# A change to a kernel

A Trainium2 kernel in raw Bass. Each change is traced through the code before it is run; then its result is given, and at the end why.

## The inputs

From the reference program:

~~~python
D_MODEL = 1024
BATCH = 1
SEQ = 512
DEPTH = 1
CONV_CH = D_MODEL
CONV_WIDTH = 31
HEAD_DIM = 64
N_Q_HEADS = D_MODEL // HEAD_DIM
N_KV_HEADS = N_Q_HEADS // 8
GROUP = N_Q_HEADS // N_KV_HEADS
WINDOW = 128
ROT_DIM = HEAD_DIM // 4
ROPE_THETA = 500000.0
W_CONV_COLS = 2 * CONV_CH
W_Q_COLS = N_Q_HEADS * HEAD_DIM
W_KV_COLS = N_KV_HEADS * HEAD_DIM
W_GATE_COLS = 2 * D_MODEL
IN_COLS = W_CONV_COLS + W_Q_COLS + 2 * W_KV_COLS + W_GATE_COLS
N_EXPERTS = 32
TOP_K = 4
D_EXPERT = D_MODEL
SWIGLU_LIMIT = 7.0
SWIGLU_ALPHA = 1.702
EXPERT_BLOCK = 128
RMS_EPS = 1e-5
LN_EPS = 1e-5
kernel_name = "hybrid_conformer_swa_sink_moe_block"
F32 = jnp.float32
_drawn_inputs = setup_inputs
def setup_inputs(seed: int = 0) -> dict:
    key = jax.random.key(seed)
    ks = jax.random.split(key, 20)
    L, D, C, E, F = DEPTH, D_MODEL, CONV_CH, N_EXPERTS, D_EXPERT
    nrm = lambda k, shape, fan: jax.random.normal(k, shape, F32) * (fan ** -0.5)
    x = jax.random.normal(ks[0], (BATCH, SEQ, D), F32)
    positions = jnp.broadcast_to(jnp.arange(SEQ, dtype=jnp.int32), (BATCH, SEQ))
    return {
        "x": x,
        "positions": positions,
        "g_mix_norm": 1.0 + 0.02 * jax.random.normal(ks[1], (L, D), F32),
        "w_in": nrm(ks[2], (L, D, IN_COLS), D),
        "w_dw": nrm(ks[3], (L, CONV_WIDTH, C), CONV_WIDTH),
        "b_dw": 0.01 * jax.random.normal(ks[4], (L, C), F32),
        "g_conv_ln": 1.0 + 0.02 * jax.random.normal(ks[5], (L, C), F32),
        "b_conv_ln": 0.01 * jax.random.normal(ks[6], (L, C), F32),
        "w_conv_out": nrm(ks[7], (L, C, D), C),
        "attn_sinks": 0.5 * jax.random.normal(ks[8], (L, N_Q_HEADS), F32),
        "w_attn_out": nrm(ks[9], (L, N_Q_HEADS * HEAD_DIM, D), N_Q_HEADS * HEAD_DIM),
        "w_out": nrm(ks[10], (L, D, D), D),
        "g_ffn_norm": 1.0 + 0.02 * jax.random.normal(ks[11], (L, D), F32),
        "w_router": nrm(ks[12], (L, D, E), D),
        "b_router": 0.01 * jax.random.normal(ks[13], (L, E), F32),
        "w_mlp1": nrm(ks[14], (L, E, D, 2 * F), D),
        "b_mlp1": 0.01 * jax.random.normal(ks[15], (L, E, 2 * F), F32),
        "w_mlp2": nrm(ks[16], (L, E, F, D), F),
        "b_mlp2": 0.01 * jax.random.normal(ks[17], (L, E, D), F32),
        "g_final": 1.0 + 0.02 * jax.random.normal(ks[18], (D,), F32),
    }
def setup_inputs(seed=0):
    import zlib
    import numpy as np
    out = dict(_drawn_inputs(seed))
    spreads = {}
    factors = {'b_conv_ln': 2.803, 'attn_sinks': 5.901, 'b_mlp1': 8.0, 'b_mlp2': 8.0, 'g_final': 2.906}
    for name, (base, spread) in spreads.items():
        noise = np.random.default_rng([zlib.crc32(name.encode()), seed]).standard_normal(out[name].shape)
        drawn = base * np.exp(spread * noise) if base else spread * noise
        out[name] = __import__('jax').numpy.asarray(drawn.astype(out[name].dtype))
    for name, factor in factors.items():
        out[name] = (out[name] * factor).astype(out[name].dtype)
    return out
~~~

## The kernel

This version passes the check below. Parts that the changes do not touch are left out, as marked.

~~~python
from contextlib import ExitStack
import numpy as np
import concourse.bass as bass
from concourse import mybir
F32 = mybir.dt.float32
F32R = mybir.dt.float32r
BF16 = mybir.dt.bfloat16
I32 = mybir.dt.int32
ALU = mybir.AluOpType
ACT = mybir.ActivationFunctionType
AX = mybir.AxisListType
P = 128
D = 1024
SEQ = 512
TT = SEQ // P
KB = D // P
TAPS = 31
HALO = TAPS - 1
CW = SEQ + HALO
HEADS = 16
KV = 2
HD = 64
WIN = 128
SCALE = HD ** -0.5
EPS = 1e-5
E = 32
TOPK = 4
CAP = 96
G = 32
NG = CAP // G
K_EACH = 6
FC = 256
LIMIT = 7.0
ALPHA = 1.702
MORE = (SEQ * TOPK) // CAP
NSLOT = 4
LIST = 3
I_MEAN, I_VAR = 10, 12
NU = 16
C_CONV, C_Q, C_KV, C_GATE, C_COUT, C_AOUT, C_WOUT, N_CHUNK = 0, 16, 24, 28, 44, 52, 60, 68
SKIP = 27
def used(n):
    return n + 1 if isinstance(n, int) and n < SKIP else n
def loads(n):
    return n // NSLOT + 1 - (n > SKIP and n % NSLOT == SKIP % NSLOT)
def upper(t, n):
    return (t.hi_early if n < C_COUT else t.hi_late)[(used(n) - 1) % 2]
K_ID, K_MEAN, K_ONE, K_ROT, K_MASK = 0, 128, 256, 384, 512
K_FREQ = K_MASK + 512
K_HALFPI = K_FREQ + 1
K_PAD = K_HALFPI + 1
K_ROW = K_PAD + NG
K_P = K_ROW + NG
K_E = K_P + 1
K_W = K_E + E
B_TRI, B_ONE, B_SLOT = 0, 128, 256
HOT = NG * P + CAP
B_TOK = B_SLOT + HOT
B_W = B_TOK + TT * 3
V_DW, V_BDW, V_GLN, V_BLN, V_GMIX, V_BR = 0, 248, 256, 264, 272, 280
V_W = 281
TWO_PI = 2.0 * np.pi
PI_A = 6.28125
PI_B = float(np.floor((TWO_PI - PI_A) * 2**20) / 2**20)
PI_C = float(TWO_PI - PI_A - PI_B)
ROUND = 1.5 * 2.0**23
MASKED = -1e30
UNROUTED = 4096.0
NOWHERE = 1024.0
# ... lines 70 to 72 left out
    def __init__(self, eng, sem):
        self.eng, self.sem, self.n = eng, sem, 0
    def add(self, ins):
        ins.then_inc(self.sem, 1)
        self.n += 1
    def sync(self, back=0, base=0):
        self.eng.wait_ge(self.sem, base + self.n - back)
    def link(self, ins, base=0):
        self.add(ins)
        self.sync(0, base)
def at(ap3, i):
    return ap3[:, bass.ds(i, 1), :].rearrange("p a n -> p (a n)")
def halves(ap, n):
    return ap.rearrange("p (a n) -> p a n", n=n)
def rotated(t, j):
    return t.kT[:, j, WIN:] if j < KV else t.qT[:, j - KV, :]
def heads_of(ap, u):
    hp, blk = (u // 8) * 4 + (u % 2) * 2, (u // 2) % 4
    return ap[:, hp:hp + 2, blk * WIN:(blk + 1) * WIN]
def dense_half(nc, t):
    bank = t.bank
    ident = t.kf[:, K_ID:K_ID + P]
    eps = t.eps[:, 0:1]
    with nc.Block() as block:
        @block.sync
        def _(sp):
# ... lines 99 to 103 left out
            with sp.Fori(1, C_KV // NSLOT) as r:
                for s in range(NSLOT):
                    sp.wait_ge(t.s_prod, (r - 1) * NSLOT + s + 1)
                    sp.dma_start(t.wring[:, s, :], t.d_dense[bass.ds(r * NSLOT + s, 1)].rearrange("a p n -> (a p) n")).then_inc(t.s_w[s], 16)
            for n in range(C_KV, C_GATE + NSLOT):
                if n != SKIP:
                    if n - NSLOT != SKIP:
                        sp.wait_ge(t.s_prod, used(n - NSLOT))
                    sp.dma_start(t.wring[:, n % NSLOT, :], t.d_dense[n]).then_inc(t.s_w[n % NSLOT], 16)
            with sp.Fori(C_GATE // NSLOT + 1, N_CHUNK // NSLOT) as r:
                for s in range(NSLOT):
                    sp.wait_ge(t.s_prod, (r - 1) * NSLOT + s)
                    sp.dma_start(t.wring[:, s, :], t.d_dense[bass.ds(r * NSLOT + s, 1)].rearrange("a p n -> (a p) n")).then_inc(t.s_w[s], 16)
            sp.wait_ge(t.s_prod, used(C_WOUT - 1))
            sp.dma_start(t.h[:, :, :], t.d_x.rearrange("(a p) d -> p a d", p=P)).then_inc(t.s_x, 16)
            sp.wait_ge(t.s_merge, 2 * KB)
            for k in range(KB - 2):
                sp.dma_start(t.w1[:, k, :], t.d_w1[0, k * P:(k + 1) * P, :]).then_inc(t.s_w1[k], 16)
            for j in range(4):
                sp.dma_start(t.w2[:, j, :, :], t.d_w2[0, j * FC:(j + 1) * FC, :].rearrange("(a p) n -> p a n", p=P)).then_inc(t.s_w2[j], 16)
            sp.wait_ge(t.s_prod, used(N_CHUNK - 1))
            for k in range(KB - 2, KB):
                sp.dma_start(t.w1[:, k, :], t.d_w1[0, k * P:(k + 1) * P, :]).then_inc(t.s_w1[k], 16)
# ... lines 127 to 131 left out
        def _(pool):
# ... lines 133 to 135 left out
            def zero_rows():
                pool.wait_ge(t.s_rope, 2)
                pool.memset(t.zrow[:, :], 0.0).then_inc(t.s_zero, 1)
                pool.wait_ge(t.s_zero, 4)
                pool.dma_start(t.d_acc[SEQ:SEQ + P, :], t.zrow[:, :]).then_inc(t.s_scat, 48)
            def weight_rest(slot, hi, count):
                pool.wait_ge(t.s_whi, count)
                pool.tensor_tensor(t.wlo[:, slot, :], t.wring[:, slot, :], hi.bitcast(F32), ALU.subtract).then_inc(t.s_wlo, 1)
            def rest(x, hi, lo, k, count):
                pool.wait_ge(t.s_hi, count)
                pool.tensor_tensor(lo[:, k, :], x[:, k, :], hi[:, k, :].bitcast(F32), ALU.subtract).then_inc(t.s_lo, 1)
            for n in range(2):
                weight_rest(n, upper(t, n), n + 1)
# ... lines 149 to 179 left out
        def _(act):
# ... lines 181 to 184 left out
            act.dma_start(t.wr[:, :], t.d_wr).then_inc(t.s_const, 16)
            def weight_upper(slot, hi, loaded):
                act.wait_ge(t.s_w[slot], loaded)
                act.activation(hi, t.wring[:, slot, :], ACT.Copy).then_inc(t.s_whi, 1)
# ... lines 189 to 202 left out
            with act.Fori(0, C_Q // NSLOT) as r:
                for s in range(NSLOT):
                    act.wait_ge(t.s_prod, r * 4 + s + 1)
                    if s % 2 == 0:
                        act.activation(t.cT[:, bass.ds(r * 2 + s // 2, 1), HALO:CW].rearrange("p a n -> p (a n)"), bank[s][:, :], ACT.Copy).then_inc(t.s_evac, 1)
# ... lines 208 to 210 left out
            with act.Fori(0, KB // NSLOT) as r:
                for s in range(NSLOT):
                    act.wait_ge(t.s_prod, r * 4 + s + C_Q + 1)
                    act.activation(at(t.qT, r * 4 + s), bank[s][:, :], ACT.Copy).then_inc(t.s_evac, 1)
                    weight_upper((s + 2) % 4, upper(t, s), (r + C_Q // 4 + (s + 2) // 4) * 16 + 16)
            for n, out in ((C_KV, t.kT[:, 0, WIN:]), (C_KV + 1, t.kT[:, 1, WIN:]), (C_KV + 2, t.vT[:, :])):
                act.wait_ge(t.s_prod, n + 1)
                act.activation(out, bank[n % NSLOT][:, :], ACT.Copy).then_inc(t.s_evac, 1)
                m = n + 2 if n + 2 < SKIP else n + 3
                weight_upper(m % NSLOT, upper(t, m), 16 * loads(m))
            for n in range(C_GATE, C_COUT):
                i = n - C_GATE
                act.wait_ge(t.s_prod, used(n))
                if i >= KB:
                    act.wait_ge(t.s_gated, i - KB + 1)
# ... lines 226 to 244 left out
            def exponentials(u):
                act.wait_ge(t.s_max, u + 1)
                for x in range(4):
                    act.activation(t.sm[:, u % 2, x, :], t.sm[:, u % 2, x, :], ACT.Exp, bias=t.negm[:, u, x:x + 1],
                                   scale=SCALE, accum_out=t.rsum[:, u, x:x + 1]).then_inc(t.s_exp, 1)
                act.activation(t.esink[:, u, :], t.esink[:, u, :], ACT.Exp).then_inc(t.s_exp, 1)
            exponentials(0)
            for k in range(KB):
                act.wait_ge(t.s_ln, k + 1)
                act.activation(t.cv_hi[:, k, :], t.cv[:, k, :], ACT.Copy).then_inc(t.s_hi, 1)
            act.wait_ge(t.s_rot, KB + KV)
            act.wait_ge(t.s_scat, 48)
            weight_upper(C_COUT % NSLOT, upper(t, C_COUT), 16 * loads(C_COUT))
            exponentials(1)
            for u in range(NU):
                act.wait_ge(t.s_pt, 2 * u + 2)
                if u:
                    act.wait_ge(t.s_pv, u)
                act.activation(t.pT[:, 0, :, :], halves(bank[4][:, :], P), ACT.Copy).then_inc(t.s_ept0, 1)
                act.wait_ge(t.s_pv, u + 1)
                act.activation(heads_of(t.o_hi, u), halves(bank[6][:, 0:2 * WIN], WIN), ACT.Copy).then_inc(t.s_eo, 1)
                if u + 2 < NU:
                    exponentials(u + 2)
                if u % 2 == 0:
                    n = C_COUT + u // 2 + 1
                    if u:
                        act.wait_ge(t.s_prod, used(n - 2))
                    weight_upper(n % NSLOT, upper(t, n), 16 * loads(n))
            n = C_AOUT + 1
            act.wait_ge(t.s_prod, used(n - 2))
            weight_upper(n % NSLOT, upper(t, n), 16 * loads(n))
            act.wait_ge(t.s_pt, 2 * NU)
            act.dma_start(t.gffn[:, :], t.d_gffn.partition_broadcast(P)).then_inc(t.s_late, 16)
            act.dma_start(t.b2[:, :], t.d_b2).then_inc(t.s_late, 16)
            act.dma_start(t.b1all[:, :], t.d_b1).then_inc(t.s_late, 16)
            for n in range(C_AOUT + 2, N_CHUNK):
                act.wait_ge(t.s_prod, used(n - 2))
                weight_upper(n % NSLOT, upper(t, n), 16 * loads(n))
                k = n - C_AOUT - 2
                if k < KB:
                    act.wait_ge(t.s_merge, KB + k + 1)
                    act.activation(t.mix_hi[:, k, :], t.mix[:, k, :], ACT.Copy).then_inc(t.s_hi, 1)
            act.activation(t.nv1[:, 0:1], t.eps[:, 0:1], ACT.Sqrt).then_inc(t.s_root, 1)
# ... lines 288 to 301 left out
        def _(pe):
            def parts(out, lhs_hi, lhs_lo, rhs_hi, rhs_lo, start, stop):
                for i, (a, b) in enumerate(((lhs_hi, rhs_hi), (lhs_lo, rhs_hi), (lhs_hi, rhs_lo))):
                    mm = pe.matmul(out, a, b, start=start and i == 0, stop=stop and i == 2)
                return mm
            def product(out, s, hi, count, rhs_hi, rhs_lo, ks=range(KB), ready=False):
                pe.wait_ge(t.s_wlo, count)
                for k in ks:
                    if ready:
                        pe.wait_ge(t.s_lo, k + 1)
                    mm = parts(out, hi[:, k * P:(k + 1) * P], t.wlo[:, s, k * P:(k + 1) * P], rhs_hi[:, k, :], rhs_lo[:, k, :], k == 0, k == KB - 1)
                if KB - 1 in ks:
                    mm.then_inc(t.s_prod, 1)
            def scores(u):
                hp, blk, kv = (u // 8) * 4 + (u % 2) * 2, (u // 2) % 4, u // 8
                if u < 2:
                    pe.wait_ge(t.s_evac, used(C_COUT - 3) if u == 0 else used(C_COUT - 1))
                    pe.wait_ge(t.s_rot, KV + 2 if u == 0 else KV + KB)
                    pe.wait_ge(t.s_zero, 3)
                if u >= 2:
                    pe.wait_ge(t.s_masked, 2 * (u - 1))
                for x in range(2):
                    for half in range(2):
                        rows = slice(half * HD, half * HD + HD)
                        mm = pe.matmul(bank[2 * (u % 2) + half][:, x * 2 * WIN:(x + 1) * 2 * WIN], t.qT[rows, hp + x, blk * WIN:(blk + 1) * WIN],
                                       t.kT[rows, kv, blk * WIN:(blk + 2) * WIN], start=True, stop=True)
                mm.then_inc(t.s_score, 1)
# ... lines 329 to 342 left out
            for n in range(C_GATE, C_COUT):
# ... lines 344 to 363 left out
                if i >= I_MEAN:
                    for j in range(2 * (i - I_MEAN), min(2 * (i - I_MEAN) + 2, KB + KV)):
                        if j >= 2:
                            pe.wait_ge(t.s_rot, j - 1)
                        else:
                            pe.wait_ge(t.s_v, 1)
                        pe.matmul(bank[4 + j % 2][:, :], t.kf[:, K_ROT:K_ROT + P], rotated(t, j), start=True, stop=True).then_inc(t.s_swap, 1)
            def turn_probs(u):
                pe.wait_ge(t.s_prob, u + 1)
                for kt in (1, 0):
                    if u:
                        pe.wait_ge((t.s_ept0, t.s_ept1)[kt], u)
                    for x in range(4):
                        mm = pe.transpose(bank[4 + kt][:, x * P:(x + 1) * P], t.sm[:, u % 2, x, kt * P:(kt + 1) * P], ident)
                    mm.then_inc(t.s_pt, 1)
            def values(u):
                blk, kv = (u // 2) % 4, u // 8
                pe.wait_ge(t.s_ept0, u + 1)
                pe.wait_ge(t.s_ept1, u + 1)
                if u:
                    pe.wait_ge(t.s_olo, u)
                for half in range(2):
                    for kt in range(2):
                        mm = pe.matmul(bank[6][half * HD:(half + 1) * HD, 0:2 * WIN], t.v[:, blk + kt, kv * HD:(kv + 1) * HD],
                                       t.pT[:, kt, 2 * half:2 * half + 2, :], start=(kt == 0), stop=(kt == 1))
                mm.then_inc(t.s_pv, 1)
            scores(1)
            for u in range(NU):
                if u + 2 < NU:
                    scores(u + 2)
                turn_probs(u)
                n = C_COUT + u // 2
                if u == 0:
                    values(0)
                if u < 2:
                    pe.wait_ge(t.s_lo, KB + 4 * u + 4)
                elif u % 2 == 0:
                    pe.wait_ge(t.s_merge, u // 2)
                product(bank[7][:, :], n % NSLOT, upper(t, n), used(n), t.cv_hi, t.cv_lo, ks=range(u % 2 * 4, u % 2 * 4 + 4))
                if u:
                    values(u)
            pe.wait_ge(t.s_masked, 2 * NU)
            pe.wait_ge(t.s_olo, NU)
            for n in range(C_AOUT, C_WOUT):
                if n >= C_AOUT + NSLOT:
                    pe.wait_ge(t.s_merge, KB + n - C_AOUT - NSLOT + 1)
                product(bank[n % NSLOT][:, :], n % NSLOT, upper(t, n), used(n), t.o_hi, t.o_lo)
            pe.wait_ge(t.s_merge, 2 * KB)
            for k in range(KB):
                n = C_WOUT + k
                pe.wait_ge(t.s_wlo, used(n))
                pe.wait_ge(t.s_lo, 2 * KB + k + 1)
                for j in range(TT):
                    for c in range(2):
# ... lines 418 to 420 left out
                    if k == KB - 1 and j < TT - 1:
                        mm.then_inc(t.s_rows, 1)
                mm.then_inc(t.s_prod, 1)
            for j in range(TT):
                pe.wait_ge(t.s_u2, j + 1)
# ... lines 426 to 437 left out
            for k in range(KB):
                for j in range(TT):
                    mm = pe.matmul(bank[4][E * j:E * (j + 1), 0:P], t.wr[:, k * E:(k + 1) * E], t.u2T[:, k, j * P:(j + 1) * P],
                                   start=(k == 0), stop=(k == KB - 1))
            mm.then_inc(t.s_route, 1)
            pe.wait_ge(t.s_lt, 1)
            pe.transpose(bank[5][:, 0:P], t.lT[:, :], ident).then_inc(t.s_route, 1)
            pe.wait_ge(t.s_sel, 1)
            selb = t.selb[:, :, :]
            pe.matmul(halves(bank[6][:, 0:TT * E], E), t.kb[:, B_TRI:B_TRI + P], selb, start=True, stop=False)
            for j in range(TT - 1):
                for i in range(j + 1, TT):
                    mm = pe.matmul(bank[6][:, i * E:(i + 1) * E], t.kb[:, B_ONE:B_ONE + P], t.selb[:, j, :], start=False, stop=(j == TT - 2))
            mm.then_inc(t.s_route, 1)
            for j in range(TT):
                mm = pe.matmul(bank[7][:, 0:E], t.kb[:, B_ONE:B_ONE + P], t.selb[:, j, :], start=(j == 0), stop=(j == TT - 1))
            mm.then_inc(t.s_route, 1)
            pe.wait_ge(t.s_gate, 1)
            pe.transpose(bank[5][:, P:2 * P], t.gate[:, :, :].rearrange("p a n -> p (a n)"), ident).then_inc(t.s_route, 1)
            pe.wait_ge(t.s_list, 1)
            for c in range(LIST):
                mm = pe.matmul(bank[7][0:1, c * P:(c + 1) * P], t.listcol[:, c:c + 1], ident, start=True, stop=True)
            mm.then_inc(t.s_listrow, 1)
            pe.wait_ge(t.s_diag, 1)
            pe.matmul(bank[4][:, 0:P], t.kf[:, K_ONE:K_ONE + P], t.diag[:, :], start=True, stop=True).then_inc(t.s_first, 1)
        @block.vector
        def _(dve):
            step = Chain(dve, t.s_dve)
            dve.memset(t.eps[:, :], EPS).then_inc(t.s_eps, 1)
# ... lines 467 to 491 left out
                def tap(k):
                    return t.cT[:, bass.ds(i, 1), k:k + SEQ].rearrange("p a n -> p (a n)")
                def weight(k):
                    return t.chan[:, bass.ds(i * TAPS + V_DW + k, 1)]
# ... lines 496 to 526 left out
            def masked(u):
# ... lines 528 to 530 left out
                if u == 0:
                    dve.wait_ge(t.s_prod, used(C_COUT - 1))
                if u >= 2:
                    dve.wait_ge(t.s_pt, 2 * (u - 1))
# ... lines 535 to 543 left out
            def output_rest(u):
                dve.wait_ge(t.s_eo, u + 1)
                dve.tensor_tensor(heads_of(t.o_lo, u), halves(bank[6][:, 0:2 * WIN], WIN), heads_of(t.o_hi, u).bitcast(F32), ALU.subtract).then_inc(t.s_olo, 1)
            def gate_conv(k):
                dve.wait_ge(t.s_prod, used(C_COUT + k))
                dve.tensor_tensor(t.mix[:, k, :], bank[7][:, :], t.gates[:, k, :], ALU.mult).then_inc(t.s_merge, 1)
            def probabilities(u):
                dve.wait_ge(t.s_exp, 5 * (u + 1))
                step.link(dve.tensor_tensor(t.rsum[:, u, :], t.rsum[:, u, :], t.esink[:, u, :], ALU.add))
                step.link(dve.reciprocal(t.rsum[:, u, :], t.rsum[:, u, :]))
                for x in range(4):
                    step.add(dve.tensor_scalar(t.sm[:, u % 2, x, :], t.sm[:, u % 2, x, :], t.rsum[:, u, x:x + 1], None, ALU.mult))
                step.sync()
                dve.sem_inc(t.s_prob, 1)
            def silu(k):
                dve.wait_ge(t.s_lna, k + 1)
                dve.tensor_tensor(t.cv[:, k, :], t.cv[:, k, :], t.xT[:, k, :], ALU.mult).then_inc(t.s_ln, 1)
# ... lines 561 to 567 left out
            for u in range(NU):
                dve.wait_ge(t.s_pt, 2 * u + 1)
                if u:
                    dve.wait_ge(t.s_pv, u)
                dve.tensor_copy(t.pT[:, 1, :, :], halves(bank[5][:, :], P)).then_inc(t.s_ept1, 1)
                if u + 2 < NU:
                    masked(u + 2)
                if u + 1 < NU:
                    probabilities(u + 1)
                output_rest(u)
                if u % 2:
                    gate_conv(u // 2)
            dve.wait_ge(t.s_merge, KB)
            for k in range(KB):
                dve.wait_ge(t.s_prod, used(C_AOUT + k))
                step.link(dve.tensor_tensor(t.odd[:, :], bank[(C_AOUT + k) % NSLOT][:, :], t.gates[:, KB + k, :], ALU.mult))
                dve.tensor_tensor(t.mix[:, k, :], t.mix[:, k, :], t.odd[:, :], ALU.add).then_inc(t.s_merge, 1)
                dve.wait_ge(t.s_merge, KB + k + 1)
            dve.wait_ge(t.s_x, 16)
            def residual(j):
                if j < TT - 1:
                    dve.wait_ge(t.s_rows, j + 1)
                else:
                    dve.wait_ge(t.s_prod, used(N_CHUNK - 1))
                for c in range(2):
                    dve.tensor_tensor(t.h[:, j, c * SEQ:(c + 1) * SEQ], t.h[:, j, c * SEQ:(c + 1) * SEQ], bank[2 * j + c][:, :], ALU.add).then_inc(t.s_h, 1)
            def normed(j):
                dve.wait_ge(t.s_root, 4 + j)
                step.link(dve.reciprocal(t.ss[:, j:j + 1], t.ss[:, j:j + 1]))
                dve.scalar_tensor_tensor(t.u2[:, j, :], t.h[:, j, :], t.ss[:, j:j + 1], t.gffn[:, :], ALU.mult, ALU.mult).then_inc(t.s_u2, 1)
            dve.wait_ge(t.s_late, 48)
            for j in range(TT):
                residual(j)
# ... lines 601 to 605 left out
            for j in range(TT):
                dve.wait_ge(t.s_ut, 2 * j + 2)
                dve.tensor_copy(t.u2T[:, 4:8, j * P:(j + 1) * P], halves(bank[2 * (j % 2) + 1][:, :], P)).then_inc(t.s_eut1, 1)
            dve.wait_ge(t.s_route, 1)
            dve.tensor_scalar(t.lT[:, :], bank[4][:, 0:P], t.chan[:, V_BR:V_BR + 1], None, ALU.add).then_inc(t.s_lt, 1)
            dve.wait_ge(t.s_route, 2)
            step.link(dve.tensor_copy(t.logits[:, :, :], halves(bank[5][:, 0:P], E)))
            for j in range(TT):
# ... lines 614 to 624 left out
            step.link(dve.tensor_tensor(t.rank[:, :, :], t.rank[:, :, :], t.room[:, :].unsqueeze(2).to_broadcast([P, TT, E]), ALU.is_le))
            step.link(dve.tensor_tensor(t.tie[:, :, :], t.tie[:, :, :], t.rank[:, :, :], ALU.mult))
            step.link(dve.tensor_tensor(t.sel[:, :, :], t.sel[:, :, :], t.tie[:, :, :], ALU.add))
            dve.tensor_copy(t.selb[:, :, :], t.sel[:, :, :]).then_inc(t.s_sel, 1)
            dve.wait_ge(t.s_gexp, TT)
            step.link(dve.tensor_tensor(t.gate[:, :, :], t.gexp[:, :, :], t.sel[:, :, :], ALU.mult))
            step.link(dve.tensor_reduce(t.room[:, :], t.gate[:, :, :], AX.X, ALU.add))
            step.link(dve.reciprocal(t.room[:, :], t.room[:, :]))
            dve.tensor_tensor(t.gate[:, :, :], t.gate[:, :, :], t.room[:, :].unsqueeze(2).to_broadcast([P, TT, E]), ALU.mult).then_inc(t.s_gate, 1)
            dve.wait_ge(t.s_route, 4)
            step.link(dve.tensor_scalar(t.tie[:, :, :], t.sel[:, :, :], -UNROUTED, UNROUTED, ALU.mult, ALU.add))
            step.add(dve.tensor_tensor(t.place[:, :, :], halves(bank[6][:, 0:TT * E], E), t.tie[:, :, :], ALU.add))
            step.link(dve.tensor_copy(t.cnt[:, :], bank[7][:, 0:E]))
            step.link(dve.tensor_scalar(t.more[:, :], t.cnt[:, :], float(CAP), None, ALU.is_gt))
            for m in range(2, -(-SEQ // CAP)):
                step.link(dve.scalar_tensor_tensor(t.more[:, :], t.cnt[:, :], float(CAP * m), t.more[:, :], ALU.is_gt, ALU.add))
            step.link(dve.tensor_tensor_scan(t.run[:, :], t.kf[:, K_ONE:K_ONE + E], t.more[:, :], 0.0, ALU.mult, ALU.add))
            extra, own, before, isx = (t.tmp[:, c:c + 1] for c in range(4))
            pnum = t.kf[:, K_P:K_P + 1]
# ... lines 644 to 665 left out
            step.link(dve.tensor_tensor(own, own, extra, ALU.subtract))
            step.link(dve.tensor_scalar(t.listcol[:, 2:3], own, 0.0, None, ALU.max))
            dve.sem_inc(t.s_list, 1)
            dve.tensor_scalar(t.diag[:, :], ident, extra, None, ALU.mult).then_inc(t.s_diag, 1)
            dve.wait_ge(t.s_listrow, 1)
            step.link(dve.tensor_copy(t.lists[:, :], bank[7][0:1, 0:LIST * P]))
            for j in range(TT):
                step.add(dve.tensor_copy(t.bring[:, j, :, 0:3], t.kb[:, B_TOK + 3 * j:B_TOK + 3 * j + 3].unsqueeze(1).to_broadcast([P, E, 3])))
            dve.wait_ge(t.s_gate, 1)
            dve.wait_ge(t.s_route, 5)
            step.add(dve.tensor_copy(t.gT[:, :], bank[5][:, P:2 * P]))
            step.link(dve.tensor_copy(t.bring[:, :, :, 3], t.gate[:, :, :]))
            dve.sem_inc(t.s_gT, 1)
            step.link(dve.tensor_tensor(t.gate[:, :, :], t.gate[:, :, :], t.bring[:, :, :, 3], ALU.subtract))
            step.link(dve.tensor_copy(t.bring[:, :, :, 4], t.gate[:, :, :]))
            step.link(dve.tensor_tensor(t.gate[:, :, :], t.gate[:, :, :], t.bring[:, :, :, 4], ALU.subtract))
            step.link(dve.tensor_copy(t.bring[:, :, :, 5], t.gate[:, :, :]))
            dve.wait_ge(t.s_first, 1)
            dve.tensor_copy(t.first[:, :], bank[4][:, 0:P]).then_inc(t.s_efirst, 1)
def mixture(nc, t):
    bank = t.bank
    ident = t.kf[:, K_ID:K_ID + P]
    PT, PX, PY = (5, 0, 1), (3, 4), (6, 7)
    PB = (0, 1, 6, 7)
    with nc.Block() as block:
        def expert_of(eng, i):
            return eng.value_load(t.lists[0:1, bass.ds(i, 1)], min_val=0, max_val=E - 1)
        def pair_count(eng):
            return eng.value_load(t.lists[0:1, P:P + 1], min_val=E // 2, max_val=(E + MORE + 1) // 2)
        @block.sync
        def _(sp):
            pairs = pair_count(sp)
            def load_w1(i, e):
                for k in range(KB):
                    sp.wait_ge(t.s_w1used, i * KB + k + 1)
                    sp.dma_start(t.w1[:, k, :], t.d_w1[bass.ds(e, 1), k * P:(k + 1) * P, :].rearrange("a p n -> (a p) n")).then_inc(t.s_w1[k], 16)
            def load_w2(j, e, side):
                sp.dma_start(t.w2p[:, side, j, :, :],
                             t.d_w2[bass.ds(e, 1), j * FC:(j + 1) * FC, :].rearrange("e (a p) n -> p (e a) n", p=P)).then_inc(t.s_w2[j], 16)
# ... lines 705 to 707 left out
            for j in range(TT):
                sp.wait_ge(t.s_acc, TT + j + 1)
                sp.dma_start(t.d_acc[j * P:(j + 1) * P, :], t.h[:, j, :]).then_inc(t.s_accout, 16)
            sp.wait_ge(t.s_accout, 16 * TT)
# ... lines 712 to 726 left out
            def gather():
                pool.indirect_dma_start(out=t.xg[:, :], out_offset=None, in_=t.d_u2, in_offset=bass.IndirectOffsetOnAxis(ap=t.gidx[:, 0:1], axis=0)).then_inc(t.s_gather, 16)
# ... lines 729 to 745 left out
        def _(act):
            n = pair_count(act) * 2
            def turn(i):
                act.wait_ge(t.s_xt, i * 2 + 1)
                act.activation(t.xe[:, 0:4, :], halves(bank[PX[0]][:, 0:4 * CAP], CAP), ACT.Copy).then_inc(t.s_xe, 1)
            turn(0)
            with act.Fori(0, n) as i:
                act.wait_ge(t.s_spread, i + 1)
                act.wait_ge(t.s_hfree, i * NG + NG)
                for half in range(2):
                    act.activation(t.b1[:, half * FC:(half + 1) * FC], bank[PY[half]][:, FC:], ACT.Copy).then_inc(t.s_b1, 1)
                for g in range(NG):
                    act.wait_ge(t.s_glu, i * NG + g + 1)
# ... lines 759 to 768 left out
        def _(pe):
            pairs = pair_count(pe)
            def dispatch(i):
                e = expert_of(pe, i)
                pe.wait_ge(t.s_hot, i + 1)
                for g in range(NG):
                    for j in range(TT):
                        pe.matmul(bank[5][:, 8 * g:8 * g + 6], t.hot[:, j, g * P:(g + 1) * P], t.bring[:, j, bass.ds(e, 1), :].rearrange("p a n -> p (a n)"),
                                  start=(j == 0), stop=(j == TT - 1))
                for j in range(TT):
                    mm = pe.matmul(bank[5][0:CAP, 32:35], t.hot[:, j, NG * P:], t.bring[:, j, bass.ds(e, 1), 0:3].rearrange("p a n -> p (a n)"),
                                   start=(j == 0), stop=(j == TT - 1), tile_position=(0, 0))
                mm.then_inc(t.s_disp, 1)
            def spread_bias(i):
                pe.wait_ge(t.s_pick, i + 1)
                for half in range(2):
                    mm = pe.matmul(bank[PY[half]][:, FC:], t.pick[:, :], t.b1all[:, half * FC:(half + 1) * FC], start=True, stop=True)
                mm.then_inc(t.s_spread, 1)
            def turn(i):
                pe.wait_ge(t.s_gather, i * 16 + 16)
                for c in range(2):
                    for x in range(4):
                        k = 4 * c + x
                        mm = pe.transpose(bank[PX[c]][:, x * CAP:(x + 1) * CAP], t.xg[:, k * P:(k + 1) * P], ident[0:CAP, 0:CAP])
                    mm.then_inc(t.s_xt, 1)
            def up(k, g):
                for c in range(4):
                    cols = t.w1[:, k, :].rearrange("p (a n) -> p a n", a=2)[:, :, c * FC:(c + 1) * FC]
                    mm = pe.matmul(halves(bank[g][c * G:(c + 1) * G, :], FC), t.xe[:, k, g * G:(g + 1) * G], cols,
                                   start=(k == 0), stop=(k == KB - 1), tile_position=(0, c * G))
                return mm
            def turn_act(i, g):
                pe.wait_ge(t.s_a, i * NG + g + 1)
                for x in range(2):
                    mm = pe.transpose(bank[PT[g]][:, x * P:(x + 1) * P], t.a[:, g, x * P:(x + 1) * P], ident)
                mm.then_inc(t.s_at, 1)
# ... lines 805 to 820 left out
            def work(i, groups, side):
# ... lines 822 to 851 left out
                else:
                    pe.wait_ge(t.s_ae, i * NG + 3)
                    pe.sem_inc(t.s_at, 1)
                down(i, 1, last, side)
                if groups == NG:
                    down(i, 2, last, side)
                else:
                    pe.wait_ge(t.s_w2used, i * 4 + 4)
                    pe.sem_inc(t.s_y, 1)
            dispatch(0)
            for c in range(2):
                for j in range(TT):
                    if c:
                        pe.wait_ge(t.s_acc, j + 1)
                    pe.matmul(bank[PB[j]][:, :], t.gT[E * j:E * (j + 1), :], t.b2[E * j:E * (j + 1), c * SEQ:(c + 1) * SEQ],
                              start=True, stop=True, tile_position=(E * j, 0)).then_inc(t.s_bias, 1)
            turn(0)
            pe.wait_ge(t.s_acc, 2 * TT)
            with pe.Fori(0, pairs) as r:
                for side in range(2):
                    i = r * 2 + side
                    pe.wait_ge(t.s_xe, i * 2 + 2)
                    pe.wait_ge(t.s_hfree, i * NG + NG)
                    pe.wait_ge(t.s_ae, i * NG + 1)
                    tokens = pe.value_load(t.lists[0:1, bass.ds(i + 2 * P, 1)], min_val=0, max_val=SEQ)
# ... lines 877 to 881 left out
        def _(dve):
# ... lines 883 to 886 left out
            def find(i, chain, base):
                e = expert_of(dve, i)
                for j in range(TT):
                    ins = dve.tensor_scalar(t.hot[:, j, :], t.kb[:, B_SLOT:B_SLOT + HOT], t.first[:, bass.ds(i, 1)],
                                            t.place[:, j, bass.ds(e, 1)], ALU.add, ALU.is_equal)
                    if j < TT - 1:
                        chain.add(ins)
                chain.sync(0, base)
                ins.then_inc(t.s_hot, 1)
            def slots(i, chain, base):
                dve.wait_ge(t.s_disp, i + 1)
                chain.add(dve.tensor_copy(t.slot[:, :, :], bank[5][:, 0:24].rearrange("p (a n) -> p a n", n=8)[:, :, 0:6]))
                dve.tensor_copy(t.rowf[:, 0:2], bank[5][0:CAP, 32:34]).then_inc(t.s_slots, 1)
                chain.sync(0, base)
                dve.wait_ge(t.s_slots, i + 2)
                q, r, one = (t.slot[:, :, c] for c in range(3))
                chain.add(dve.tensor_tensor(t.rowf[:, 2:3], t.rowf[:, 0:1], t.rowf[:, 1:2], ALU.add))
                chain.add(dve.tensor_tensor(q, q, r, ALU.add))
                chain.link(dve.tensor_tensor(one, one, t.kf[:, K_PAD:K_PAD + NG], ALU.mult), base)
                dve.tensor_scalar(t.gidx[:, :], t.rowf[:, 2:3], 0.25, None, ALU.mult).then_inc(t.s_gidx, 1)
                chain.add(dve.tensor_tensor(q, q, t.kf[:, K_ROW:K_ROW + NG], ALU.add))
                chain.link(dve.tensor_tensor(t.slot[:, :, 3], t.slot[:, :, 3], t.slot[:, :, 4], ALU.add), base)
                chain.link(dve.tensor_tensor(t.srow[:, bass.ds(i * NG, NG)], q, one, ALU.add), base)
                chain.link(dve.tensor_tensor(t.sgate[:, bass.ds(i * NG, NG)], t.slot[:, :, 3], t.slot[:, :, 5], ALU.add), base)
            def pick(i):
                e = expert_of(dve, i)
                dve.tensor_copy(halves(t.pick[:, :], G), t.kf[:, bass.ds(e * 4 + K_ID, 4)].unsqueeze(2).to_broadcast([P, 4, G])).then_inc(t.s_pick, 1)
            def turn(i):
                dve.wait_ge(t.s_xt, i * 2 + 2)
                dve.tensor_copy(t.xe[:, 4:8, :], halves(bank[PX[1]][:, 0:4 * CAP], CAP)).then_inc(t.s_xe, 1)
# ... lines 917 to 929 left out
            def swiglu(i, g):
                dve.wait_ge(t.s_sig, i * NG + g + 1)
                dve.tensor_tensor(t.a[:, g, :], t.a[:, g, :], t.sig[:, g, :], ALU.mult).then_inc(t.s_a, 1)
            def turned(i, g):
                dve.wait_ge(t.s_at, i * NG + g + 1)
                dve.tensor_copy(t.aT[:, g, :, :], halves(bank[PT[g]][:, 0:2 * P], P)).then_inc(t.s_ae, 1)
            pre = Chain(dve, t.s_pre)
            pick(0)
            dve.sem_inc(t.s_slots, 1)
            find(0, pre, 0)
            slots(0, pre, 0)
            for x in range(2 * TT):
                half = t.h[:, x % TT, x // TT * SEQ:(x // TT + 1) * SEQ]
                dve.wait_ge(t.s_bias, x + 1)
                dve.tensor_tensor(half, half, bank[PB[x % len(PB)]][:, :], ALU.add).then_inc(t.s_acc, 1)
            turn(0)
            STEPS = 3 + 8 + 2 * NG
            with dve.Fori(0, n) as i:
                step, base = Chain(dve, t.s_step), i * STEPS
                find(i + 1, step, base)
                slots(i + 1, step, base)
                dve.wait_ge(t.s_spread, i + 1)
                dve.sem_inc(t.s_passed, 1)
                pick(i + 1)
                dve.wait_ge(t.s_scat, i * 48 + 48)
# ... lines 955 to 968 left out
        def _(sp):
            sp.dma_start(t.gfin[:, :], t.d_gfin.partition_broadcast(P)).then_inc(t.s_fin, 16)
            for j in range(TT):
                sp.dma_start(t.h[:, j, :], t.d_acc[j * P:(j + 1) * P, :]).then_inc(t.s_hin[j], 16)
            for j in range(TT):
                sp.wait_ge(t.s_res, j + 1)
                sp.dma_start(t.out[j * P:(j + 1) * P, :], t.u2[:, j, :]).then_inc(t.s_out, 16)
            sp.wait_ge(t.s_out, 16 * TT)
        @block.scalar
        def _(act):
            for j in range(TT):
                act.wait_ge(t.s_hin[j], 16)
                act.activation(t.u2[:, j, :], t.h[:, j, :], ACT.Square, accum_out=t.ss[:, j:j + 1]).then_inc(t.s_fss, 1)
                act.wait_ge(t.s_fss, j + 1)
                act.activation(t.ss[:, j:j + 1], t.ss[:, j:j + 1], ACT.Sqrt, bias=t.eps[:, 0:1], scale=1.0 / D).then_inc(t.s_froot, 1)
        @block.vector
        def _(dve):
            dve.wait_ge(t.s_fin, 16)
            for j in range(TT):
                dve.wait_ge(t.s_froot, j + 1)
                dve.reciprocal(t.ss[:, j:j + 1], t.ss[:, j:j + 1]).then_inc(t.s_frec, 1)
                dve.wait_ge(t.s_frec, j + 1)
                dve.scalar_tensor_tensor(t.u2[:, j, :], t.h[:, j, :], t.ss[:, j:j + 1], t.gfin[:, :], ALU.mult, ALU.mult).then_inc(t.s_res, 1)
def build(nc, io):
    with ExitStack() as ctx:
# ... lines 994 to 1010 left out
        def sb(name, shape, dt=F32):
            return ctx.enter_context(nc.sbuf_tensor(name, shape, dt))
        def rounded(name, shape):
            tensor = sb(name, shape)
            place = nc.sbuf_base - 4 * shape[1]
            return tensor, nc.alloc_sbuf_tensor_at(name + "_r", tuple(shape), F32R, offset=place)
        def sem(name):
            return ctx.enter_context(nc.semaphore(name))
        def sems(name, n):
            return [sem(f"{name}_{i}") for i in range(n)]
        t.d_acc = nc.dram_tensor("acc", (SEQ + P, D), F32, kind="Internal").ap()
        t.d_acc4 = t.d_acc.rearrange("r (c n) -> (r c) n", n=FC)
        t.d_u2 = nc.dram_tensor("u2_rows", (SEQ, D), F32, kind="Internal").ap()
# ... lines 1024 to 1033 left out
        t.cv_hi = t.mix_hi = halves(big_r[:, 12288:16384], SEQ)
        t.cv_lo = halves(big_r[:, 16640:20736], SEQ)
# ... lines 1036 to 1063 left out
        t.gffn, t.b2 = sm[:, 0:1024], sm[:, 1024:2048]
# ... lines 1065 to 1078 left out
        t.lT, t.gT, t.diag, t.first = (sb(x, [P, P]) for x in ("lT", "gT", "diag", "first"))
# ... lines 1080 to 1088 left out
        t.bank = [ctx.enter_context(nc.psum_tensor(f"bank{i}", [P, 512], F32)) for i in range(8)]
# ... lines 1090 to 1096 left out
        t.s_lo = sem("s_lo")
# ... lines 1098 to 1105 left out
        t.s_prod = sem("s_prod")
# ... lines 1107 to 1119 left out
        t.s_late = sem("s_late")
# ... lines 1121 to 1134 left out
        t.s_merge = sem("s_merge")
        t.s_u2 = sem("s_u2")
        t.s_route = sem("s_route")
# ... lines 1138 to 1140 left out
        t.s_gT = sem("s_gT")
        t.s_acc = sem("s_acc")
        t.s_bias = sem("s_bias")
# ... lines 1144 to 1160 left out
        t.s_gather = sem("s_gather")
# ... lines 1162 to 1232 left out
def lay_out(a):
    def blocks(w):
        n = w.shape[1] // P
        return w.reshape(KB, P, n, P).transpose(2, 1, 0, 3).reshape(n, P, KB * P)
    def by_channel(v):
        return v.reshape(KB, P).T
# ... lines 1239 to 1247 left out
    router_bias = np.tile(a["b_router"][0], TT).reshape(P, 1)
# ... lines 1249 to 1251 left out
    return {
# ... lines 1253 to 1257 left out
        "d_b2": np.tile(a["b_mlp2"][0], (TT, 1)), "d_b1": b1,
        "d_w1": a["w_mlp1"][0], "d_w2": a["w_mlp2"][0],
    }
def kernel(**inputs):
    import concourse.bacc as bacc
    from concourse.bass_utils import run_bass_kernel_spmd as run
    arrays = {k: np.ascontiguousarray(v) for k, v in lay_out({k: np.asarray(v) for k, v in inputs.items()}).items()}
    nc = bacc.Bacc("TRN2", target_bir_lowering=False, num_devices=1)
    io = {name: nc.dram_tensor(f"in_{name}", x.shape, mybir.dt.from_np(x.dtype), kind="ExternalInput").ap() for name, x in arrays.items()}
    io["out"] = nc.dram_tensor("out_rows", (SEQ, D), F32, kind="ExternalOutput").ap()
    build(nc, io)
    r = run(nc, [{f"in_{k}": v for k, v in arrays.items()}], core_ids=[0])
    return r.results[0]["out_rows"].reshape(1, SEQ, D)
~~~

## The check

Each version is built for the chip and then run in the instruction-level simulator with its race detector on. The run must end, and the outputs must be finite and agree with the reference within bounds. A version can fail by a data race, a semaphore race, a deadlock, NaN or inf, wrong values, a read of memory that it has not written, or a refusal by the build. The simulator fills memory that was never written with NaN and refuses most reads of bytes that still belong to an earlier tile. The race detector takes semaphore waits and drains, with what follows from them, as order. Queue order serves between TensorE's matmuls and transposes, except in the row-tile case below; on another engine it does not order a compute instruction's write after an earlier compute instruction's read, whatever the distance. It also counts as data races, when nothing orders them, two engines on one PSUM bank and 32-partition quadrant, reads included; two matmuls from different row tiles of one tiling mode into one bank and quadrant; and two Pool instructions in which different Q7 cores both read or both write the same 16 partitions, the cores being counted from each operand's start partition. A wait on an engine's compute instruction covers its earlier compute instructions. Most reads of SBUF or PSUM bytes last written under another tensor's name are refused, padding included.

## Change 1, to the kernel above

~~~diff
--- before.py
+++ after.py
@@ -36,6 +36,7 @@
 NSLOT = 4
 LIST = 3
 I_MEAN, I_VAR = 10, 12
+LAG = 2
 NU = 16
 C_CONV, C_Q, C_KV, C_GATE, C_COUT, C_AOUT, C_WOUT, N_CHUNK = 0, 16, 24, 28, 44, 52, 60, 68
 SKIP = 27
@@ -86,6 +87,12 @@
     return ap.rearrange("p (a n) -> p a n", n=n)
 def rotated(t, j):
     return t.kT[:, j, WIN:] if j < KV else t.qT[:, j - KV, :]
+def bias_part(x):
+    return x % TT, x // TT, (0, 1, 2, 3, 6, 7, 0, 1)[x]
+def gated_bias(pe, t, x):
+    j, c, b = bias_part(x)
+    pe.matmul(t.bank[b][:, :], t.gT[E * j:E * (j + 1), :], t.b2[E * j:E * (j + 1), c * SEQ:(c + 1) * SEQ],
+              start=True, stop=True, tile_position=(E * j, 0)).then_inc(t.s_bias, 1)
 def heads_of(ap, u):
     hp, blk = (u // 8) * 4 + (u % 2) * 2, (u // 2) % 4
     return ap[:, hp:hp + 2, blk * WIN:(blk + 1) * WIN]
@@ -265,14 +272,15 @@
                 act.activation(heads_of(t.o_hi, u), halves(bank[6][:, 0:2 * WIN], WIN), ACT.Copy).then_inc(t.s_eo, 1)
                 if u + 2 < NU:
                     exponentials(u + 2)
-                if u % 2 == 0:
-                    n = C_COUT + u // 2 + 1
-                    if u:
-                        act.wait_ge(t.s_prod, used(n - 2))
+                if u == 0:
+                    weight_upper((C_COUT + 1) % NSLOT, upper(t, C_COUT + 1), 16 * loads(C_COUT + 1))
+                elif u % 2 == 0 and u > LAG:
+                    n = C_COUT + u // 2
+                    act.wait_ge(t.s_prod, used(n - 2))
                     weight_upper(n % NSLOT, upper(t, n), 16 * loads(n))
-            n = C_AOUT + 1
-            act.wait_ge(t.s_prod, used(n - 2))
-            weight_upper(n % NSLOT, upper(t, n), 16 * loads(n))
+            for n in range(C_AOUT, C_AOUT + 2):
+                act.wait_ge(t.s_prod, used(n - 2))
+                weight_upper(n % NSLOT, upper(t, n), 16 * loads(n))
             act.wait_ge(t.s_pt, 2 * NU)
             act.dma_start(t.gffn[:, :], t.d_gffn.partition_broadcast(P)).then_inc(t.s_late, 16)
             act.dma_start(t.b2[:, :], t.d_b2).then_inc(t.s_late, 16)
@@ -387,21 +395,23 @@
                         mm = pe.matmul(bank[6][half * HD:(half + 1) * HD, 0:2 * WIN], t.v[:, blk + kt, kv * HD:(kv + 1) * HD],
                                        t.pT[:, kt, 2 * half:2 * half + 2, :], start=(kt == 0), stop=(kt == 1))
                 mm.then_inc(t.s_pv, 1)
+            def half_product(x):
+                n = C_COUT + x // 2
+                if x < 2:
+                    pe.wait_ge(t.s_lo, KB + 4 * x + 4)
+                elif x % 2 == 0:
+                    pe.wait_ge(t.s_merge, x // 2)
+                product(bank[7][:, :], n % NSLOT, upper(t, n), used(n), t.cv_hi, t.cv_lo, ks=range(x % 2 * 4, x % 2 * 4 + 4))
             scores(1)
             for u in range(NU):
                 if u + 2 < NU:
                     scores(u + 2)
                 turn_probs(u)
-                n = C_COUT + u // 2
-                if u == 0:
-                    values(0)
-                if u < 2:
-                    pe.wait_ge(t.s_lo, KB + 4 * u + 4)
-                elif u % 2 == 0:
-                    pe.wait_ge(t.s_merge, u // 2)
-                product(bank[7][:, :], n % NSLOT, upper(t, n), used(n), t.cv_hi, t.cv_lo, ks=range(u % 2 * 4, u % 2 * 4 + 4))
-                if u:
-                    values(u)
+                if u >= LAG:
+                    half_product(u - LAG)
+                values(u)
+            for x in range(NU - LAG, NU):
+                half_product(x)
             pe.wait_ge(t.s_masked, 2 * NU)
             pe.wait_ge(t.s_olo, NU)
             for n in range(C_AOUT, C_WOUT):
@@ -454,6 +464,10 @@
             mm.then_inc(t.s_route, 1)
             pe.wait_ge(t.s_gate, 1)
             pe.transpose(bank[5][:, P:2 * P], t.gate[:, :, :].rearrange("p a n -> p (a n)"), ident).then_inc(t.s_route, 1)
+            pe.wait_ge(t.s_gT, 1)
+            pe.wait_ge(t.s_late, 48)
+            for x in range(TT):
+                gated_bias(pe, t, x)
             pe.wait_ge(t.s_list, 1)
             for c in range(LIST):
                 mm = pe.matmul(bank[7][0:1, c * P:(c + 1) * P], t.listcol[:, c:c + 1], ident, start=True, stop=True)
@@ -575,8 +589,9 @@
                 if u + 1 < NU:
                     probabilities(u + 1)
                 output_rest(u)
-                if u % 2:
-                    gate_conv(u // 2)
+                if u % 2 and u > LAG:
+                    gate_conv((u - LAG) // 2)
+            gate_conv(KB - 1)
             dve.wait_ge(t.s_merge, KB)
             for k in range(KB):
                 dve.wait_ge(t.s_prod, used(C_AOUT + k))
@@ -631,6 +646,8 @@
             step.link(dve.tensor_reduce(t.room[:, :], t.gate[:, :, :], AX.X, ALU.add))
             step.link(dve.reciprocal(t.room[:, :], t.room[:, :]))
             dve.tensor_tensor(t.gate[:, :, :], t.gate[:, :, :], t.room[:, :].unsqueeze(2).to_broadcast([P, TT, E]), ALU.mult).then_inc(t.s_gate, 1)
+            dve.wait_ge(t.s_route, 5)
+            dve.tensor_copy(t.gT[:, :], bank[5][:, P:2 * P]).then_inc(t.s_gT, 1)
             dve.wait_ge(t.s_route, 4)
             step.link(dve.tensor_scalar(t.tie[:, :, :], t.sel[:, :, :], -UNROUTED, UNROUTED, ALU.mult, ALU.add))
             step.add(dve.tensor_tensor(t.place[:, :, :], halves(bank[6][:, 0:TT * E], E), t.tie[:, :, :], ALU.add))
@@ -672,10 +689,8 @@
             for j in range(TT):
                 step.add(dve.tensor_copy(t.bring[:, j, :, 0:3], t.kb[:, B_TOK + 3 * j:B_TOK + 3 * j + 3].unsqueeze(1).to_broadcast([P, E, 3])))
             dve.wait_ge(t.s_gate, 1)
-            dve.wait_ge(t.s_route, 5)
-            step.add(dve.tensor_copy(t.gT[:, :], bank[5][:, P:2 * P]))
+            dve.wait_ge(t.s_gT, 1)
             step.link(dve.tensor_copy(t.bring[:, :, :, 3], t.gate[:, :, :]))
-            dve.sem_inc(t.s_gT, 1)
             step.link(dve.tensor_tensor(t.gate[:, :, :], t.gate[:, :, :], t.bring[:, :, :, 3], ALU.subtract))
             step.link(dve.tensor_copy(t.bring[:, :, :, 4], t.gate[:, :, :]))
             step.link(dve.tensor_tensor(t.gate[:, :, :], t.gate[:, :, :], t.bring[:, :, :, 4], ALU.subtract))
@@ -686,7 +701,6 @@
     bank = t.bank
     ident = t.kf[:, K_ID:K_ID + P]
     PT, PX, PY = (5, 0, 1), (3, 4), (6, 7)
-    PB = (0, 1, 6, 7)
     with nc.Block() as block:
         def expert_of(eng, i):
             return eng.value_load(t.lists[0:1, bass.ds(i, 1)], min_val=0, max_val=E - 1)
@@ -859,12 +873,10 @@
                     pe.wait_ge(t.s_w2used, i * 4 + 4)
                     pe.sem_inc(t.s_y, 1)
             dispatch(0)
-            for c in range(2):
-                for j in range(TT):
-                    if c:
-                        pe.wait_ge(t.s_acc, j + 1)
-                    pe.matmul(bank[PB[j]][:, :], t.gT[E * j:E * (j + 1), :], t.b2[E * j:E * (j + 1), c * SEQ:(c + 1) * SEQ],
-                              start=True, stop=True, tile_position=(E * j, 0)).then_inc(t.s_bias, 1)
+            for x in range(TT, 2 * TT):
+                if x >= TT + 2:
+                    pe.wait_ge(t.s_acc, x - TT - 1)
+                gated_bias(pe, t, x)
             turn(0)
             pe.wait_ge(t.s_acc, 2 * TT)
             with pe.Fori(0, pairs) as r:
@@ -939,9 +951,10 @@
             find(0, pre, 0)
             slots(0, pre, 0)
             for x in range(2 * TT):
-                half = t.h[:, x % TT, x // TT * SEQ:(x // TT + 1) * SEQ]
+                j, c, b = bias_part(x)
+                half = t.h[:, j, c * SEQ:(c + 1) * SEQ]
                 dve.wait_ge(t.s_bias, x + 1)
-                dve.tensor_tensor(half, half, bank[PB[x % len(PB)]][:, :], ALU.add).then_inc(t.s_acc, 1)
+                dve.tensor_tensor(half, half, bank[b][:, :], ALU.add).then_inc(t.s_acc, 1)
             turn(0)
             STEPS = 3 + 8 + 2 * NG
             with dve.Fori(0, n) as i:
~~~

### Trace

1. The hunks, in order.
 - `LAG = 2` is new.
 - `bias_part(x)` gives (x%4, x//4, bank from `(0,1,2,3,6,7,0,1)`). `gated_bias` issues one row-tile matmul and increments `s_bias`.
 - ACT: chunk 45's upper part stays at u=0, chunks 46..51 move to u=4..14, and chunks 52 and 53 follow the loop.
 - PE attention: `half_product(x)` on bank 7 runs two units late, and the last two run after the loop.
 - PE routing: waits on `s_gT` and `s_late`, then bias parts 0..3 into banks 0..3.
 - DVE: `gate_conv` is delayed, with `gate_conv(KB - 1)` after the loop.
 - DVE: the copy to `gT` moves earlier and carries the `s_gT` increment. The old copy and `sem_inc` go.
 - mixture: `PB` goes, PE issues parts 4..7 with new `s_acc` waits, and DVE reads the bank from `bias_part`.

2. ACT weights. `used(n)` is n for n ≥ 27. At u=4, n=46 waits for `s_prod` 44, and at u=14, n=51 waits for 49. The tail gives n=52 (waits 50) and n=53 (waits 51), and the untouched loop starts at 54. The order 45, 46, ..., 53 has no gap or repeat, so the `s_whi` counts stay aligned. `upper` alternates two buffers, and each write waits for the product of n-2, the last reader of that buffer.

3. PE and DVE in attention: is there a cycle?
 - First: u=0 and 1 run only scores, turn and values. At u=2, `half_product(0)` waits for `s_lo` 12 and `s_wlo` 44. At u=3, `half_product(1)` completes product 44 (`s_prod` 44).
 - Middle: DVE at u=3 runs `masked(5)`, `probabilities(4)`, `output_rest(3)`, then `gate_conv(0)`, which waits for `s_prod` 44. PE at u=4 needs `s_masked` 10 and `s_prob` 5, both issued by DVE before that `gate_conv`, then `s_merge` 1 from it. ACT at u=4 waits for `s_prod` 44, already issued at PE u=3. Product 46 starts at PE u=6 and needs the weight written at ACT u=4.
 - Last: DVE at u=15 runs `gate_conv(6)` on `s_prod` 50, from `half_product(13)` at PE u=15. `half_product(14)` waits for `s_merge` 7, `half_product(15)` raises `s_prod` to 51, and `gate_conv(7)` follows. Odd u from 3 to 15 gives seven calls, plus one makes eight, so `s_merge` reaches KB.
 No cycle appears in the printed lines.

4. Bank 7 reuse: product x=2 waits `s_merge` 1, so DVE has read the previous result. Bank 6 keeps its `s_olo` and `s_pv` waits. `mix_hi` shares bytes with `cv_hi`, but its first write waits for `s_merge` 9, which follows `gate_conv(7)` and thus product 51. The left-out aliases of `mix` and the left-out part of `masked` are not judged.

5. `gT`: who writes it before the new PE read? DVE waits `s_route` 5 (the gate transpose into bank 5), copies, and increments `s_gT` on that copy. PE waits `s_gT` 1. PE's route increments 3, 4 and 5 need only `s_sel` and `s_gate`, both issued before DVE's wait, so no cycle arises. The later overwrite of `t.gate` still follows the `s_route` 5 wait. `Chain.n` counts only issued links, so removing one `step.add` shifts nothing. No printed line other than the new ones waits on `s_gT`.

6. `b2` on PE: ACT issues three DMAs on `s_late`, 16 each, and PE waits for the full 48. The Trainium skill's DMA page says only the full increment shows that all data has landed; 48 is the sum of all three, so none can be partial. `b2` lies in `sm`, and the DMAs follow `s_pt` 32, so the transposes that read `sm` are done.

7. Banks 0..3 at the routing stage. Their last printed users are DVE's: the `u2T` copies for banks 1 and 3, the residual additions for banks 0 and 2. DVE's copies out of banks 1 and 3 precede its own `s_gT` copy. The other half of `u2T` has to be copied before PE's router matmuls read `t.u2T`; that wait is in left-out lines. Parts 0..3 are row tiles 0..3 in four distinct banks, so no two row tiles share a bank. The remaining PE writes of that block go to banks 7 and 4.

8. Mixture, parts 4..7. x=4 goes to bank 6 and x=5 to bank 7, whose readers were DVE instructions of the previous block. x=6 goes to bank 0 after `s_acc` 6-5=1, meaning DVE has added part 0. x=7 goes to bank 1 after `s_acc` 2. Those two reuses are closed. The highest `s_acc` value PE has waited for here is 2.

9. Which banks still hold unread parts then? Parts 2 and 3 sit in banks 2 and 3, and DVE reads them as additions 3 and 4 (`s_acc` 3 and 4). The next PE call is `turn(0)`, with `PX = (3, 4)`: `pe.transpose(bank[PX[c]][:, x * CAP:(x + 1) * CAP], ...)` with c=0 writes bank 3, columns 0..383, all four quadrants. Its only wait is `pe.wait_ge(t.s_gather, i * 16 + 16)`, so 16. The `pe.wait_ge(t.s_acc, 2 * TT)` stands after `turn(0)`.

10. Could `s_gather` 16 imply that DVE has read bank 3? The gather uses `t.gidx`, which DVE writes in `slots(0, pre, 0)`, before its bias loop. A gather that follows `s_gidx` therefore says nothing about addition 4. Pool's call site is left out, but nothing printed ties the first gather to `s_acc`. The trailing chain in `slots` and the `s_acc` waits on x=6 and x=7 reach addition 2 only. So DVE's read of bank 3 for part 3 and PE's transposes into bank 3 are unordered. The removed `PB = (0, 1, 6, 7)` kept clear of banks 3 and 4.

11. Consequence. The same bank and all quadrants are read by DVE and written by PE without order. The skill's PSUM page calls that a collision, and the check counts it as a data race. If PE writes first, part 3 is lost and values would also be wrong. ACT's `turn(0)` then reads bank 3 after `s_xt` 1, equally unordered with DVE's read. Bank 2 is safe: the work on it comes after `s_acc` 8.

12. Weighing: the lag, the weight order, `gT` and `b2` close. The bank 3 overlap is missing an order on every schedule, so the race detector should flag it whether or not the values happen to survive. The forecast is a data race on PSUM bank 3 between DVE's addition of part 3 and PE's `turn(0)`, with wrong values as the lesser possibility.

Verdict before the run: it fails with a data race (chance of passing: 5 in 100).

### Result

The version failed with a data race.

~~~text
PsumBankConflict: PSUM bank conflict (core 0): PE WRITE(bank3) and the earlier DVE READ(bank3) both use PSUM bank 3, partitions 0-31, and nothing orders them: the earlier instruction is DVE instruction #690 and engine PE is only synchronized with DVE instructions through #688.
Prior Instruction I-6180 : DVE TensorTensor wait:S[s_bias]>=4 out=[dt.float32@uT_set+3072:[[4096, 128], [1, 512]]] in=[dt.float32@uT_set+3072:[[4096, 128], [1, 512]], dt.float32@bank3_set:[[512, 128], [1, 512]]] op=AluOpType.add  update:S[s_acc]++1
Current Instruction I-4899 :  PE Matmult wait:S[s_gather]>=16 out=[dt.float32@bank3_set:[[512, 128], [1, 96]]] in=[dt.float32@kf_set:[[1065, 96], [1, 96]], dt.float32@ring_set:[[4096, 96], [1, 128]]] start_tensor_calc=True stop_tensor_calc=True is_transpose=True tile_size=(128, 128) tile_position=(0, 0) 
~~~

## Trying a fix

Steps 9 and 10 found this fault. DVE #690 waits `s_bias` 4, so it is the addition of part 3; #688 is the second addition, reached through `s_acc` 2. The 96-column PE transpose opens `turn(0)`. PE must wait for `s_acc` 4 before it.

~~~diff
--- before.py
+++ after.py
@@ -878,4 +878,5 @@
                     pe.wait_ge(t.s_acc, x - TT - 1)
                 gated_bias(pe, t, x)
+            pe.wait_ge(t.s_acc, TT)
             turn(0)
             pe.wait_ge(t.s_acc, 2 * TT)
~~~

`s_acc` 4 is raised by the addition that reads bank 3, so the transposes, and ACT's read after `s_xt` 1, now follow it. That addition needs only `s_bias` 4, issued in the previous block, so no cycle arises. Bank 2 is next written after `s_acc` 8, and banks 6, 0 and 1 have their order. No count or space changes. The remaining risk is a fault in left-out lines that this one hid, which seems small. Chance of passing: 90 in 100.

The patched version passed the check.

The run confirms that the wait orders bank 3 and builds no deadlock; the patched version was not run on a chip. It cures the fault and gives up the overlap of `turn(0)` with additions 3 and 4.

"needs only `s_bias` 4" is false: DVE first runs `slots(0, pre, 0)`, which waits for `s_disp` 1, raised by PE's earlier `dispatch(0)`. Bank 2's later writers rest partly on left-out lines. "must" overstates: part 3 could also be issued in `mixture` into a bank outside `PX`, as before the change.

## Why change 1 failed

The rule is the check's: two engines on one PSUM bank and quadrant need an order. The Trainium skill's PSUM page gives the hardware side: overlap raises `PSUM_COLLISION` and mostly returns wrong data. Before the change, `PB` kept bias parts out of `turn(0)`'s banks. If the transposes came wholly first, columns 0 to 383 of part 3 would be lost, so a chip can give wrong values; how often was not tested.

The trace in hindsight. The forecast was right. Steps 9 and 10 decided it.

Step 5 is false in "`Chain.n` counts only issued links": `add` itself does `self.n += 1`. The removed `step.add` lowers the count and the increments on `s_dve` alike, so its conclusion stands. Step 2 says too much in "each write waits for the product of n-2": chunk 45 is written under `if u == 0:` with no `s_prod` wait, as it was before the change, and in the printed lines it is the first use of its `hi_late` buffer, so nothing follows from the slip. Step 11 says too much in "part 3 is lost": the transposes of `turn(0)` write columns 0 to 383 of bank 3, so columns 384 to 511 would stay.

The result settles step 10's open doubt: the gather's unprinted call site gives no order past the second addition. Step 11's second hazard, ACT's read of bank 3 against DVE's, is absent from the patched version, because `s_xt` 1 now follows `s_acc` 4. Steps 4 and 7 left `masked` and part of `u2T` to left-out lines.

To carry over. When results are moved to other PSUM banks and left there across a block, list the next access to each new bank by an engine other than the pending reader's, and check that it is ordered after that reader. Do so for every such bank, not only for the banks reused in the same loop.
